# A change to a kernel

A Trainium2 kernel in raw Bass. Each change is traced through the code before it is run; then its result is given, and at the end why.

## The inputs

From the reference program:

~~~python
D_MODEL = 1024
BATCH = 1
SEQ = 1024
DEPTH = 1
DEC_BATCH = 8
DEC_SEQ = 8
PAST_LEN = 8192
PAGE_SIZE = 128
CONV_DIM = D_MODEL // 2
CONV_W = 3
GLA_HEADS = 4
GLA_DK = D_MODEL // 2
GLA_DV = D_MODEL
GLA_HEAD_K = GLA_DK // GLA_HEADS
GLA_HEAD_V = GLA_DV // GLA_HEADS
GLA_GATE_RANK = 16
GLA_GATE_TAU = 16.0
GLA_CHUNK = 16
PEER_HEADS = 8
PEER_NKEYS = 128
PEER_EXPERTS = PEER_NKEYS * PEER_NKEYS
PEER_QDIM = 256
PEER_HALF = PEER_QDIM // 2
PEER_TOPK = 16
PEER_BLOCK = 128
N_MOD = 6
EPS = 1e-6
IN_SIZES = (CONV_DIM, CONV_DIM, CONV_DIM, GLA_DK, GLA_DK, GLA_DV, GLA_DV, D_MODEL, D_MODEL, GLA_GATE_RANK)
W_IN_COLS = sum(IN_SIZES)
kernel_name = "hybrid_conv_gla_peer_decoder_step"
_drawn_inputs = setup_inputs
def setup_inputs(seed: int = 0) -> dict:
    key = jax.random.key(seed)
    ks = jax.random.split(key, 26)
    def nrm(k, shape, scale):
        return jax.random.normal(k, shape, jnp.float32) * scale
    def gain(k, width):
        return 1.0 + nrm(k, (DEPTH, width), 0.05)
    return {
        'x_prompt': nrm(ks[0], (BATCH, SEQ, D_MODEL), 1.0),
        'x_sample': nrm(ks[1], (DEC_BATCH, DEC_SEQ, D_MODEL), 1.0),
        'c_prompt': nrm(ks[2], (BATCH, D_MODEL), 1.0),
        'c_sample': nrm(ks[3], (DEC_BATCH, D_MODEL), 1.0),
        'state_conv': nrm(ks[4], (DEPTH, DEC_BATCH, CONV_W - 1, CONV_DIM), 1.0),
        'state_gla': nrm(ks[5], (DEPTH, DEC_BATCH, GLA_HEADS, GLA_HEAD_K, GLA_HEAD_V), 1.0),
        'norm_mix_pre': gain(ks[6], D_MODEL),
        'norm_mix_post': gain(ks[7], D_MODEL),
        'norm_ffn_pre': gain(ks[8], D_MODEL),
        'norm_ffn_post': gain(ks[9], D_MODEL),
        'w_ada': nrm(ks[10], (DEPTH, D_MODEL, N_MOD * D_MODEL), 0.5 * D_MODEL ** -0.5),
        'b_ada': nrm(ks[11], (DEPTH, N_MOD * D_MODEL), 0.02),
        'w_in': nrm(ks[12], (DEPTH, D_MODEL, W_IN_COLS), D_MODEL ** -0.5),
        'conv_w': nrm(ks[13], (DEPTH, CONV_W, CONV_DIM), CONV_W ** -0.5),
        'conv_b': nrm(ks[14], (DEPTH, CONV_DIM), 0.02),
        'w_alpha': nrm(ks[15], (DEPTH, GLA_GATE_RANK, GLA_DK), GLA_GATE_RANK ** -0.5),
        'b_alpha': nrm(ks[16], (DEPTH, GLA_DK), 0.1),
        'gla_norm_w': gain(ks[17], GLA_DV),
        'w_proj_a': nrm(ks[18], (DEPTH, CONV_DIM, D_MODEL), CONV_DIM ** -0.5),
        'w_proj_b': nrm(ks[19], (DEPTH, GLA_DV, D_MODEL), GLA_DV ** -0.5),
        'w_out': nrm(ks[20], (DEPTH, D_MODEL, D_MODEL), D_MODEL ** -0.5),
        'peer_wq': nrm(ks[21], (DEPTH, D_MODEL, PEER_HEADS * PEER_QDIM), D_MODEL ** -0.5),
        'peer_subkeys': nrm(ks[22], (DEPTH, PEER_HEADS, 2, PEER_NKEYS, PEER_HALF), PEER_HALF ** -0.5),
        'peer_u': nrm(ks[23], (DEPTH, PEER_EXPERTS, D_MODEL), D_MODEL ** -0.5),
        'peer_v': nrm(ks[24], (DEPTH, PEER_EXPERTS, D_MODEL), PEER_HEADS ** -0.5),
    }
def setup_inputs(seed=0):
    import zlib
    import numpy as np
    out = dict(_drawn_inputs(seed))
    spreads = {}
    factors = {'norm_ffn_post': 3.907, 'conv_b': 2.772}
    for name, (base, spread) in spreads.items():
        noise = np.random.default_rng([zlib.crc32(name.encode()), seed]).standard_normal(out[name].shape)
        drawn = base * np.exp(spread * noise) if base else spread * noise
        out[name] = __import__('jax').numpy.asarray(drawn.astype(out[name].dtype))
    for name, factor in factors.items():
        out[name] = (out[name] * factor).astype(out[name].dtype)
    return out
~~~

## The kernel

This version passes the check below. Parts that the changes do not touch are left out, as marked.

~~~python
import numpy as np
import concourse.bass as bass
from concourse import mybir
from concourse.alu_op_type import AluOpType as ALU
from contextlib import ExitStack
F32 = mybir.dt.float32
F32R = mybir.dt.float32r
BF16 = mybir.dt.bfloat16
U32 = mybir.dt.uint32
ACT = mybir.ActivationFunctionType
AX = mybir.AxisListType
P = 128
D = 1024
KD = D // P
SEQ = 1024
NSEQ, LSEQ = 8, 8
T = SEQ + NSEQ * LSEQ
NC = 1 + NSEQ
NT = -(-T // P)
TAIL = T - (NT - 1) * P
# ... lines 21 to 23 left out
CW = 3
# ... lines 25 to 28 left out
PH, NK, TOPK = 8, 128, 16
HK = PH * TOPK
GR = 32
# ... lines 32 to 34 left out
    def __init__(self, eng, sem, base=0):
        self.eng, self.sem, self.base, self.n = eng, sem, base, 0
    def __call__(self, ins, passed=None):
# ... lines 38 to 42 left out
def rows(t):
    return P if t < NT - 1 else TAIL
# ... lines 45 to 64 left out
class Scope:
# ... lines 66 to 75 left out
    def sb(self, name, shape, dt=F32):
        return self.tensors.enter_context(self.nc.sbuf_tensor(f"{self.name}_{name}", shape, dt))
    def ps(self, name, shape):
        return self.tensors.enter_context(self.nc.psum_tensor(f"{self.name}_{name}", shape, F32))
    def sem(self, name):
        self.sems.append(self.nc.alloc_semaphore(f"{self.name}_{name}"))
        return self.sems[-1]
# ... lines 83 to 92 left out
def split(nc, pool, hi, lo, raw, high, low, count):
    nc.gpsimd.tensor_copy(hi, raw).then_inc(high, 1)
    pool.wait_ge(high, count)
    nc.gpsimd.tensor_tensor(lo, raw, hi.bitcast(F32), ALU.subtract).then_inc(low, 1)
def norm_squares(nc, act, s, src, sq, ready=None, chunks=range(KD)):
# ... lines 98 to 116 left out
def norm_sems(sc, tag=""):
# ... lines 118 to 136 left out
        step(nc.vector.scalar_tensor_tensor(out=x[:, k, 0:SEQ], in0=tmp[:, 0:SEQ], scalar=gain[:, k, 0:1],
                                            in1=x[:, k, 0:SEQ], op0=ALU.mult, op1=ALU.add))
        nc.vector.tensor_tensor(x[:, k, SEQ:T], x[:, k, SEQ:T], tmp[:, SEQ:T], ALU.add).then_inc(done, 1)
def condition_phase(nc, A, G):
    with Scope(nc, "cond") as sc:
# ... lines 142 to 157 left out
        sig, silu, w_used, r_out, t_mm, mod_out, own, ready, done, high, low = (sc.sem(n) for n in (
            "sig silu w_used r_out t_mm mod_out own ready done high low").split())
        ns = norm_sems(sc)
        PS = G["PS"]
# ... lines 162 to 249 left out
                step(nc.vector.tensor_tensor(G["gate"][:, n], seg(gate), g(2 * n + 1), ALU.mult))
# ... lines 251 to 253 left out
def heads_phase(nc, A, G):
    with Scope(nc, "gla") as sc:
# ... lines 256 to 258 left out
        h_hi, h_lo, PS = G["h_hi"], G["h_lo"], G["PS"]
# ... lines 260 to 279 left out
        S = sc.sb("S", [P, DV])
# ... lines 281 to 295 left out
        M = {n: sc.sem(n) for n in names}
# ... lines 297 to 299 left out
        tiles = [(t, rows(t), 0 if t < NT - 1 else 1) for t in range(NT)]
# ... lines 301 to 356 left out
                    pool.sem_inc(M["passed"], 1)
# ... lines 358 to 360 left out
            pe.sem_inc(M["r_mm"], 6)
            pe.sem_inc(M["v_mm"], NT)
# ... lines 363 to 439 left out
                    nc.tensor.transpose(PS[:, 5, 0:DK], K[:, LV, :], G["ident"][:, :]).then_inc(M["t_mm"], 1)
# ... lines 441 to 546 left out
        def _(dve):
# ... lines 548 to 555 left out
            with dve.Fori(0, H) as i:
                step = Steps(dve, M["own"], OWN * i + 1)
# ... lines 558 to 632 left out
                for e in range(2):
                    step(nc.vector.tensor_tensor(r[:, e, :], r[:, e, :], sg[:, e, :], ALU.mult))
                    nc.vector.scalar_tensor_tensor(out=o[:, e, :], in0=o[:, e, :], scalar=gnorm[:, bass.ds(2 * i + e, 1)],
                                                   in1=r[:, e, :], op0=ALU.mult, op1=ALU.mult).then_inc(M["normed"], 1)
                dve.wait_ge(M["normed"], 2 * i + 2)
                assert step.n == OWN
class Weights:
    def __init__(self, sc, blocks, used, sources):
# ... lines 641 to 643 left out
        self.high, self.low, self.passed = sc.sem("w_high"), sc.sem("w_low"), sc.sem("w_passed")
        self.landed = [sc.sem(f"w_in{b}") for b in range(blocks)]
    def bring(self, sp, steps, between=None):
        def step(i, later=True):
            for b, src in enumerate(self.sources):
                if later:
                    sp.wait_ge(self.low, self.n * (i - 1) + b + 1)
                nk = src(0).shape[1]
                sp.dma_start(self.raw[:, b, 0:nk], src(i)).then_inc(self.landed[b], 16)
        step(0, later=False)
# ... lines 654 to 657 left out
    def first_highs(self, nc, act):
        for b, src in enumerate(self.sources):
            nk = src(0).shape[1]
            act.wait_ge(self.landed[b], 16)
            nc.scalar.activation(self.hi[:, b, 0:nk], self.raw[:, b, 0:nk], ACT.Copy).then_inc(self.high, 1)
    def first_lows(self, nc, dve):
        for b, src in enumerate(self.sources):
            nk = src(0).shape[1]
            dve.wait_ge(self.high, b + 1)
            nc.vector.tensor_tensor(self.lo[:, b, 0:nk], self.raw[:, b, 0:nk], self.hi[:, b, 0:nk].bitcast(F32),
                                    ALU.subtract).then_inc(self.low, 1)
    def split(self, nc, pool, steps):
        pool.wait_ge(self.low, self.n)
        with pool.Fori(1, steps) as i:
            for b, src in enumerate(self.sources):
                nk = src(0).shape[1]
                pool.wait_ge(self.landed[b], 16 * i + 16)
                sem, first, more = self.used(b)
                pool.wait_ge(sem, more * (i - 1) + first)
                pool.sem_inc(self.passed, 1)
                split(nc, pool, self.hi[:, b, 0:nk], self.lo[:, b, 0:nk], self.raw[:, b, 0:nk], self.high, self.low,
                      self.n * i + b + 1)
# ... lines 680 to 682 left out
def split_inputs(nc, sc, tag, hi, lo, raw, source, chunks):
    slots = raw.shape[1]
    landed = [sc.sem(f"{tag}_in{b}") for b in range(slots)]
    high, low = sc.sem(f"{tag}_high"), sc.sem(f"{tag}_low")
# ... lines 687 to 691 left out
    def highs(act):
        for k in range(chunks):
            act.wait_ge(landed[k % slots], 16 * (k // slots) + 16)
            nc.scalar.activation(hi[:, k, :], raw[:, k % slots, :], ACT.Copy).then_inc(high, 1)
    def lows(dve):
        for k in range(chunks):
            dve.wait_ge(high, k + 1)
            nc.vector.tensor_tensor(lo[:, k, :], raw[:, k % slots, :], hi[:, k, :].bitcast(F32), ALU.subtract).then_inc(low, 1)
    return fetch, highs, lows, low
def conv_phase(nc, A, G):
    with Scope(nc, "conv") as sc:
        NB = 6
        PS = G["PS"]
# ... lines 705 to 711 left out
        small_in, c_mm, h_mm, b_mm, c_out, u_out, b_out, conv_out, own, saved = (sc.sem(n) for n in (
# ... lines 713 to 716 left out
        OPS = 3 + 2 * CW
# ... lines 718 to 732 left out
        def _(pe):
            with pe.Fori(0, CC // 2) as i:
                for n in range(NB):
# ... lines 736 to 742 left out
                    for last in w.project(nc, pe, 2 * i + c, kind, sets(n), G["h_hi"], G["h_lo"]):
                        last.then_inc((c_mm, h_mm, b_mm)[kind], 1)
        @block.scalar
        def _(act):
            act.sem_inc(b_out, 3)
            w.first_highs(nc, act)
            with act.Fori(0, CC // 2) as i:
                for n in (0, 2, 3, 5):
# ... lines 751 to 756 left out
                    for b, (t0, m) in enumerate(TB):
                        act.wait_ge(mm, 6 * i + 3 * c + b + 1)
                        nc.scalar.activation(dst[:, t0:t0 + m], sets(n)[b][:, 0:m], ACT.Copy).then_inc(out, 1)
        @block.vector
        def _(dve):
# ... lines 762 to 767 left out
            with dve.Fori(0, CC // 2) as i:
                step = Steps(dve, own, 2 * OPS * i + 1)
                for c in range(2):
                    ch = bass.ds(2 * i + c, 1)
                    step(nc.vector.tensor_copy(us[:, :, 0:CW - 1], past[:, ch].rearrange("p a s w -> p (a s) w")))
                    for b, (t0, m) in enumerate(TB):
                        dve.wait_ge(h_mm, 6 * i + 3 * c + b + 1)
# ... lines 775 to 795 left out
                    nc.vector.tensor_tensor(a_in[:, ch].rearrange("p a t -> p (a t)"), y[:, :], bg[:, :],
                                            ALU.mult).then_inc(conv_out, 1)
                    dve.wait_ge(conv_out, 2 * i + c + 2)
                    assert step.n == OPS * (c + 1)
def gate_phase(nc, A, G):
    with Scope(nc, "side") as sc:
        PS = G["PS"]
        sig = sc.sb("sig", [P, 2, 2, T])
        mm, out, free = (sc.sem(n) for n in "mm out free".split())
        saved = [sc.sem(f"saved{b}") for b in range(2)]
# ... lines 806 to 843 left out
def merge_phase(nc, A, G):
    with Scope(nc, "merge") as sc:
        PS, merged = G["PS"], G["merged"]
# ... lines 847 to 851 left out
        mm, part, done = (sc.sem(n) for n in "mm part done".split())
        sig_in = sc.sem("sig_in")
# ... lines 854 to 881 left out
        def _(dve):
# ... lines 883 to 885 left out
            with dve.Fori(0, KD) as i:
                dve.wait_ge(sig_in, 16 * i + 16)
                for n in range(2):
                    for b, (t0, m) in enumerate(TB):
                        dve.wait_ge(mm, 6 * i + 3 * n + b + 1)
                        nc.vector.tensor_tensor(parts[:, n, t0:t0 + m], sets(n)[b][:, 0:m], sig[:, n, t0:t0 + m],
                                                ALU.mult).then_inc(part, 1)
                dve.wait_ge(part, 6 * i + 12)
                nc.vector.tensor_tensor(merged[:, bass.ds(i, 1)].rearrange("p a t -> p (a t)"), parts[:, 0, :], parts[:, 1, :],
                                        ALU.add).then_inc(done, 1)
# ... lines 896 to 898 left out
        self.first, self.second, self.n = first, second, n
# ... lines 900 to 902 left out
def out_phase(nc, A, G):
    with Scope(nc, "out") as sc:
        NB = 2
        PS, merged = G["PS"], G["merged"]
# ... lines 907 to 911 left out
        x_in, mm, m_out, own, saved, high, low = (sc.sem(n) for n in "x_in mm m_out own saved high low".split())
        x2_done, h2_done = sc.sem("x2_done"), sc.sem("h2_done")
# ... lines 914 to 948 left out
        def _(act):
            act.sem_inc(m_out, 6)
            for k in range(KD):
                if k == KD // 2:
                    w.first_highs(nc, act)
                nc.scalar.activation(m_hi[:, k, :], merged[:, k, :], ACT.Copy).then_inc(high, 1)
            with act.Fori(0, KD // NB) as i:
                for n in range(NB):
                    for b, (t0, q) in enumerate(TB):
                        act.wait_ge(mm, 6 * i + 3 * n + b + 1)
                        nc.scalar.activation(m[:, bass.ds(2 * i + n, 1), t0:t0 + q].rearrange("p a t -> p (a t)"),
                                             sets(n)[b][:, 0:q], ACT.Copy).then_inc(m_out, 1)
# ... lines 961 to 967 left out
            for k in range(KD):
                act.wait_ge(h2_done, k + 1)
                nc.scalar.activation(m_hi[:, k, :], m[:, k, :], ACT.Copy).then_inc(high, 1)
        @block.vector
        def _(dve):
            step = Steps(dve, own)
            for k in range(KD):
# ... lines 975 to 977 left out
                nc.vector.tensor_tensor(m_lo[:, k, :], merged[:, k, :], m_hi[:, k, :].bitcast(F32),
                                        ALU.subtract).then_inc(low, 1)
# ... lines 980 to 984 left out
def stream_weights(sp, steps, w, w_in, used, sources):
    for b, src in enumerate(sources):
        sp.dma_start(w[:, b, 0:src(0).shape[1]], src(0)).then_inc(w_in[b], 16)
    with sp.Fori(1, steps) as i:
        for b, src in enumerate(sources):
            mm, first, more = used(b)
            sp.wait_ge(mm, more * (i - 1) + first)
            sp.dma_start(w[:, b, 0:src(0).shape[1]], src(i)).then_inc(w_in[b], 16)
def keys_phase(nc, A, G):
    with Scope(nc, "keys") as sc:
        NB = 2
        PS = G["PS"]
# ... lines 997 to 1004 left out
        w_in = [sc.sem(f"w_in{b}") for b in range(NB)]
        sub_in, q_mm, q_out, s_mm, s_out, own, listed, passed, high, low, q_free, passed_pool = (sc.sem(n) for n in (
            "sub_in q_mm q_out s_mm s_out own listed passed high low q_free passed_pool").split())
        kept = sc.sem("kept")
# ... lines 1009 to 1013 left out
        OPS = 5
        @block.sync
        def _(sp):
            stream_weights(sp, PH, w, w_in, lambda b: (low, b + 1, NB), [lambda i, b=b: A["w_query"][2 * i + b] for b in range(NB)])
            sp.wait_ge(listed, 2 * PH + 2)
# ... lines 1019 to 1022 left out
        def _(pe):
            pe.wait_ge(sub_in, 16)
            with pe.Fori(0, PH) as i:
                for n in range(NB):
                    pe.wait_ge(low, NB * i + n + 1)
# ... lines 1028 to 1039 left out
        def _(pool):
            pool.wait_ge(low, NB)
            with pool.Fori(1, PH) as i:
                for n in range(NB):
                    pool.wait_ge(w_in[n], 16 * i + 16)
                    pool.wait_ge(q_free, NB * i + n + 1)
# ... lines 1046 to 1048 left out
        def _(act):
# ... lines 1050 to 1052 left out
            for n in range(NB):
                act.wait_ge(w_in[n], 16)
                nc.scalar.activation(w_hi[:, n], w[:, n], ACT.Copy).then_inc(high, 1)
            with act.Fori(0, PH) as i:
                for n in range(NB):
                    for b, (t0, m) in enumerate(TB):
                        act.wait_ge(q_mm, 6 * i + 3 * n + b + 1)
                        nc.scalar.activation(qT[:, n, t0:t0 + m], sets(n)[b][:, 0:m], ACT.Copy).then_inc(q_out, 1)
                    act.sem_inc(q_free, 1)
                for n in range(NB):
                    act.wait_ge(s_mm, 2 * i + n + 1)
                    act.wait_ge(listed, 2 * i + n + 1)
                    nc.scalar.activation(s1[:, n, 0:NT - 1, :], pairbank(n), ACT.Copy).then_inc(s_out, 1)
                    nc.scalar.activation(s1[0:TAIL, n, NT - 1, :], lone(n), ACT.Copy).then_inc(s_out, 1)
        @block.vector
        def _(dve):
            dve.sem_inc(listed, 2)
            for n in range(NB):
                dve.wait_ge(high, n + 1)
                nc.vector.tensor_tensor(w_lo[:, n], w[:, n], w_hi[:, n].bitcast(F32), ALU.subtract).then_inc(low, 1)
# ... lines 1073 to 1075 left out
            with dve.Fori(0, PH) as i:
                for n in range(NB):
                    step = Steps(dve, own, OPS * (NB * i + n) + 2)
                    dve.wait_ge(s_out, 4 * i + 2 * n + 6)
                    dve.sem_inc(passed, 1)
# ... lines 1081 to 1095 left out
                    for dst, src in ((G["best"], best), (G["place"], place)):
                        last = nc.vector.tensor_copy(dst[:, 0:NT - 1, side, :].rearrange("p t a k -> p t (a k)"), src[:, 0:NT - 1, :])
                        last = nc.vector.tensor_copy(dst[0:TAIL, NT - 1, side, :].rearrange("p a k -> p (a k)"), src[0:TAIL, NT - 1, :])
                    step(last)
                    dve.sem_inc(listed, 1)
def token_order(t):
    groups = rows(t) // GR
    return [(c, j) for c in range(GR) for j in range(groups)]
# ... lines 1104 to 1341 stand in the diff
                sv = best[:, t].rearrange("p (h s) k -> p h s k", s=2)
                si = place[:, t].rearrange("p (h s) k -> p h s k", s=2)
                if part == 0:
                    step(nc.vector.tensor_tensor(sums[:].rearrange("p h (a b) -> p h a b", a=TOPK),
                                                 sv[:, :, 0, :, None].broadcast_to([P, PH, TOPK, TOPK]),
                                                 sv[:, :, 1, None, :].broadcast_to([P, PH, TOPK, TOPK]), ALU.add), M["passed"])
                    for hh in range(PH):
                        last = nc.vector.max(top[:, hh, 0:8], sums[:, hh, :])
                    step(last, M["passed"])
                    for hh in range(PH):
                        nc.vector.max_index(at[:, hh, 0:8], top[:, hh, 0:8], sums[:, hh, :])
                        last = nc.vector.match_replace(sums2[:, hh, :], top[:, hh, 0:8], sums[:, hh, :], LOWEST)
                    step(last, M["passed"])
                if part == 1:
                    for hh in range(PH):
                        last = nc.vector.max(top[:, hh, 8:16], sums2[:, hh, :])
                    step(last, M["passed"])
                    for hh in range(PH):
                        last = nc.vector.max_index(at[:, hh, 8:16], top[:, hh, 8:16], sums2[:, hh, :])
                    step(last)
                    nc.vector.tensor_tensor(diff[:], top[:], top[:, :, 0:1].broadcast_to([P, PH, TOPK]),
                                            ALU.subtract).then_inc(M["d_out"], 1)
                    atf = at[:].rearrange("p h k -> p (h k)")
                    step(nc.vector.tensor_scalar(half[0][:, :], atf, 4, None, ALU.logical_shift_right))
                    step(nc.vector.tensor_scalar(half[1][:, :], atf, TOPK - 1, None, ALU.bitwise_and))
                    for n in range(2):
                        step(nc.vector.tensor_copy(halff[n][:, :], half[n][:, :]))
                if part in (2, 3):
                    n = part - 2
                    step(nc.vector.tensor_tensor(eq, halff[n][:, :, None].broadcast_to([P, HK, TOPK]),
# ... lines 1372 to 1434 stand in the diff
        x, acc = sc.sb("x", [P, KD, T]), sc.sb("acc", [P, KD, T])
        sq = sc.sb("sq", [P, 2, T])
        root, tmp = sc.sb("root", [P, T]), sc.sb("tmp", [P, T])
        x_in, acc_in, own, done, saved = (sc.sem(n) for n in "x_in acc_in own done saved".split())
        ns = norm_sems(sc)
# ... lines 1440 to 1442 left out
        def _(sp):
            sp.dma_start(acc[:], A["peer"]).then_inc(acc_in, 16)
# ... lines 1445 to 1466 left out
        G = {"PS": top.ps("PS", [P, 8, 512])}
# ... lines 1468 to 1490 left out
def blocks_of(w):
    k, n = w.shape
    return np.ascontiguousarray(w.reshape(k // P, P, n // P, P).transpose(2, 1, 0, 3))
def arrange(i):
    i = {k: np.asarray(v) for k, v in i.items()}
    sizes = (D // 2, D // 2, D // 2, H * DK, H * DK, H * DV, H * DV, D, D, RANK)
    cuts = np.cumsum((0,) + sizes)
    part = [i["w_in"][0][:, a:b] for a, b in zip(cuts[:-1], cuts[1:])]
    bg, cg, hin, q, k, v, r, ga, gb = (blocks_of(p) for p in part[:9])
# ... lines 1500 to 1506 stand in the diff
        "ada_bias": chunked(i["b_ada"][0]),
        "gains": chunked(np.concatenate([i["norm_mix_pre"], i["norm_mix_post"], i["norm_ffn_pre"], i["norm_ffn_post"]])),
        "w_ada": i["w_ada"][0].reshape(KD, P, 12, 512).transpose(2, 1, 0, 3),
        "w_low": part[9].reshape(KD, P, RANK).transpose(1, 0, 2),
        "w_alpha": np.concatenate([i["w_alpha"][0], i["b_alpha"]]),
        "gla_norm": chunked(i["gla_norm_w"][0]),
        "seq_rows": seq_rows, "mask_sums": sums, "mask_pairs": pairs,
        "w_heads": np.stack([q, k, v[0::2], v[1::2], r[0::2], r[1::2]], 1),
        "state": i["state_gla"][0].transpose(1, 2, 0, 3),
        "conv_w": chunked(i["conv_w"][0]), "conv_b": chunked(i["conv_b"][0]),
        "conv_state": chunked(i["state_conv"][0]).transpose(0, 3, 1, 2),
        "w_conv": np.stack([cg, hin, bg], 1),
        "w_gate_ab": np.stack([ga, gb], 1),
# ... lines 1520 to 1527 stand in the diff
         "out_gla_p": (H, DK, DV), "out_gla_s": (H, DK, NSEQ, DV)}
_SCRATCH = {"ob": (H, P, 2, T), "a_in": (P, CC, T), "sig": (KD, P, 2, T), "x2": (P, KD, T), "h2": (P, KD, T), "peer": (P, KD, T), "best": (P, NT, 2 * PH, TOPK), "place": (P, NT, 2 * PH, TOPK)}
def kernel(**inputs):
    import concourse.bacc as bacc
    from concourse.bass_utils import run_bass_kernel_spmd
    nc = bacc.Bacc("TRN2", target_bir_lowering=False, num_devices=1)
    arrays, A = {}, {}
    for name, a in arrange(inputs).items():
        arrays[f"in_{name}"] = a
        A[name] = nc.dram_tensor(f"in_{name}", a.shape, F32, kind="ExternalInput").ap()
    for name, shape in _OUTS.items():
        A[name] = nc.dram_tensor(name, shape, F32, kind="ExternalOutput").ap()
    for name, shape in _SCRATCH.items():
        A[name] = nc.dram_tensor(f"scratch_{name}", shape, F32, kind="Internal").ap()
# ... lines 1542 to 1549 left out
~~~

## The check

Each version is built for the chip and then run in the instruction-level simulator with its race detector on. The run must end, and the outputs must be finite and agree with the reference within bounds. A version can fail by a data race, a semaphore race, a deadlock, NaN or inf, wrong values, a read of memory that it has not written, or a refusal by the build. The simulator fills memory that was never written with NaN and refuses most reads of bytes that still belong to an earlier tile.

## Change 1, to the kernel above

~~~diff
--- before.py
+++ after.py
@@ -1104,238 +1104,209 @@
 def gather_phase(nc, A, G):
     with Scope(nc, "peer") as sc:
         PS = G["PS"]
-        NUV, NZ, ND, BT = 11, 3, 4, 4
-        uv = sc.sb("uv", [P, NUV, 2 * D])
+        NU, NV, NZ, BT = 8, 12, 3, 4
+        u, v = sc.sb("u", [P, NU, D]), sc.sb("v", [P, NV, D])
         best, place = sc.sb("best", [P, NT, 2 * PH, TOPK]), sc.sb("place", [P, NT, 2 * PH, TOPK])
         zw = sc.sb("zw", [P, NZ * BT, 2 * GR - 1])
-        dots, ge = sc.sb("dots", [P, ND, BT]), sc.sb("ge", [P, ND, BT])
+        dots, ge, w = sc.sb("dots", [P, 2, HK]), sc.sb("ge", [P, HK]), sc.sb("w", [P, HK])
+        wT = sc.sb("wT", [P, 2, P])
         sums, sums2 = sc.sb("sums", [P, PH, TOPK * TOPK]), sc.sb("sums2", [P, PH, TOPK * TOPK])
         top, at = sc.sb("top", [P, PH, TOPK]), sc.sb("at", [P, PH, TOPK], U32)
         half = [sc.sb(f"half{n}", [P, HK], U32) for n in range(2)]
         halff = [sc.sb(f"halff{n}", [P, HK]) for n in range(2)]
         eq = sums2[:].rearrange("p h (k a) -> p (h k) a", a=TOPK)
-        route = sc.sb("route", [P, 3, HK])
-        routeT = sc.sb("routeT", [P, 2, 3, P])
-        idx = sc.sb("idx", [P, 2, P], U32)
+        pair = sc.sb("pair", [P, 2, HK])
+        gate = sc.sb("gate", [P, 2, HK])
+        expert = sc.sb("expert", [P, HK])
+        idx, idxT = sc.sb("idx", [P, 2, HK], U32), sc.sb("idxT", [P, 3, P], U32)
         diff, total = sc.sb("diff", [P, PH, TOPK]), sc.sb("total", [P, PH])
         h = sc.sb("h", [P, KD, P])
-        first, second = sc.sb("first", [P, KD, P], BF16), sc.sb("second", [P, KD, P])
-        third = sc.sb("third", [P, KD, P], BF16)
-        hp = sc.sb("hp", [P, KD, P // GR, 3, GR], BF16)
-        hT = sc.sb("hT", [3 * GR, 2, P // GR, D], BF16)
-        sel, sel_in = sc.sb("sel", [3 * GR, GR, P], BF16), sc.sb("sel_in", [3 * GR, GR])
-        ident = sc.sb("ident", [P, P], BF16)
+        hT = sc.sb("hT", [P, 2, D])
         y, yT = sc.sb("y", [P, D]), sc.sb("yT", [P, KD, P])
-        names = ("lists_in sel_landed ready zeros own passed d_out e_out r_mm r_out idx_set h_in h_one h_two h_three h_four "
-                 "x_mm x_out spread dotted gelled weighed v_mm y_out y_mm yT_out y_saved").split()
+        names = ("lists_in zeros own passed d_out e_out n_mm n_set idx_set h_in h_mm h_out "
+                 "dotted gelled weighed w_mm w_out spread v_mm y_out y_mm yT_out y_saved").split()
         M = {n: sc.sem(n) for n in names}
-        uv_in = [sc.sem(f"uv_in{b}") for b in range(NUV)]
+        u_in = [sc.sem(f"u_in{b}") for b in range(NU)]
+        v_in = [sc.sem(f"v_in{b}") for b in range(NV)]
         block = sc.block()
-        OPS = 18
+        OPS = 19
         tiles = range(NT)
         order = [token_order(t) for t in tiles]
         before = [sum(len(order[q]) for q in range(t)) for t in tiles]
         per = [len(order[t]) // BT for t in tiles]
         batches = [sum(per[:t]) for t in tiles]
         row = lambda c, j: j * GR + c
+        NB = P // BT
         @block.sync
         def _(sp):
             sp.dma_start(best[:], A["best"]).then_inc(M["lists_in"], 16)
             sp.dma_start(place[:], A["place"]).then_inc(M["lists_in"], 16)
-            sp.dma_start(sel_in[:], A["sel"]).then_inc(M["sel_landed"], 16)
             for t in tiles:
                 if t:
-                    sp.wait_ge(M["h_four"], t)
+                    sp.wait_ge(M["h_mm"], 2 * t)
                 sp.dma_start(h[:, :, 0:rows(t)], A["h2"][:, :, t * P:t * P + rows(t)]).then_inc(M["h_in"], 16)
-                if t:
-                    sp.wait_ge(M["yT_out"], 2 * t)
-                    sp.dma_start(A["peer"][:, :, (t - 1) * P:t * P], yT[:]).then_inc(M["y_saved"], 16)
-            sp.wait_ge(M["yT_out"], 2 * NT)
-            sp.dma_start(A["peer"][:, :, (NT - 1) * P:T], yT[:, :, 0:TAIL]).then_inc(M["y_saved"], 16)
+                if t >= 2:
+                    sp.wait_ge(M["yT_out"], 2 * (t - 1))
+                    sp.dma_start(A["peer"][:, :, (t - 2) * P:(t - 1) * P], yT[:]).then_inc(M["y_saved"], 16)
+            for t in (NT - 2, NT - 1):
+                sp.wait_ge(M["yT_out"], 2 * t + 2)
+                sp.dma_start(A["peer"][:, :, t * P:t * P + rows(t)], yT[:, :, 0:rows(t)]).then_inc(M["y_saved"], 16)
             sp.wait_ge(M["y_saved"], 16 * NT)
         @block.gpsimd
         def _(pool):
             nc.gpsimd.memset(zw[:], 0.0).then_inc(M["zeros"], 1)
-            def remainder(t):
-                m = rows(t)
-                pool.wait_ge(M["h_one"], t + 1)
-                nc.gpsimd.tensor_tensor(second[:, :, 0:m], h[:, :, 0:m], first[:, :, 0:m], ALU.subtract).then_inc(M["h_two"], 1)
-            def last_piece(t):
-                m = rows(t)
-                pool.wait_ge(M["h_three"], t + 1)
-                pool.wait_ge(M["h_two"], t + 1)
-                nc.gpsimd.tensor_tensor(hp[:, :, 0:m // GR, 2, :], second[:, :, 0:m].rearrange("p k (j c) -> p k j c", c=GR),
-                                        third[:, :, 0:m].rearrange("p k (j c) -> p k j c", c=GR),
-                                        ALU.subtract).then_inc(M["h_four"], 1)
-            remainder(0)
-            last_piece(0)
-            for t in tiles:
-                pool.wait_ge(M["idx_set"], t + 1)
-                for i, (c, j) in enumerate(order[t]):
-                    n = before[t] + i
-                    if n >= NUV:
-                        pool.wait_ge(M["v_mm"], (n - NUV) // BT + 1)
-                    nc.gpsimd.indirect_dma_start(out=uv[:, n % NUV, :], out_offset=None, in_=A["uv"],
-                                                 in_offset=bass.IndirectOffsetOnAxis(ap=idx[:, t % 2, row(c, j):row(c, j) + 1], axis=0)
-                                                 ).then_inc(uv_in[n % NUV], 16)
-                    if i == 44 and t + 1 < NT:
-                        remainder(t + 1)
-                    if i == 64 and t + 1 < NT:
-                        last_piece(t + 1)
+            def fetch_u(t, s):
+                n = HK * t + s
+                if n >= NU:
+                    pool.wait_ge(M["dotted"], n - NU + 1)
+                nc.gpsimd.indirect_dma_start(out=u[0:rows(t), n % NU, :], out_offset=None, in_=A["u"],
+                                             in_offset=bass.IndirectOffsetOnAxis(ap=idx[0:rows(t), t % 2, s:s + 1], axis=0)
+                                             ).then_inc(u_in[n % NU], 16)
+            def fetch_v(t, i):
+                c, j = order[t][i]
+                n = before[t] + i
+                if n >= NV:
+                    pool.wait_ge(M["v_mm"], (n - NV) // BT + 1)
+                nc.gpsimd.indirect_dma_start(out=v[:, n % NV, :], out_offset=None, in_=A["v"],
+                                             in_offset=bass.IndirectOffsetOnAxis(ap=idxT[:, t % 3, row(c, j):row(c, j) + 1], axis=0)
+                                             ).then_inc(v_in[n % NV], 16)
+            for t in range(NT + 1):
+                if t < NT:
+                    pool.wait_ge(M["idx_set"], t + 1)
+                    pool.wait_ge(M["n_set"], t + 1)
+                for n in range(P):
+                    if t < NT:
+                        fetch_u(t, n)
+                    if t and n < len(order[t - 1]):
+                        fetch_v(t - 1, n)
         @block.tensor
         def _(pe):
-            def turn(t):
+            def turn(t, e):
                 m = rows(t)
-                pe.wait_ge(M["h_four"], t + 1)
-                pe.wait_ge(M["h_three"], t + 1)
-                for j in range(m // GR):
-                    for e in range(2):
-                        n = 2 * (4 * t + j) + e
-                        pe.wait_ge(M["x_out"], n)
-                        for k in range(KD // 2):
-                            last = nc.tensor.matmul(PS[0:3 * GR, 6, k * P:(k + 1) * P],
-                                                    hp[:, e * KD // 2 + k, j].rearrange("p n c -> p (n c)"), ident[:, :],
-                                                    start=True, stop=True)
-                        last.then_inc(M["x_mm"], 1)
-            def routes(t):
+                pe.wait_ge(M["h_in"], 16 * t + 16)
+                pe.wait_ge(M["h_out"], 2 * (t - 1) + e + 1 if t else 0)
+                for k in range(KD // 2):
+                    last = nc.tensor.transpose(PS[0:m, e, k * P:(k + 1) * P], h[:, e * KD // 2 + k, 0:m], G["ident"][:, :])
+                last.then_inc(M["h_mm"], 1)
+            def names_turned(t):
+                m = rows(t)
                 pe.wait_ge(M["own"], OPS * t + OPS)
-                pe.wait_ge(M["r_out"], t)
-                pe.wait_ge(M["yT_out"], max(2 * (t - 1), 0))
-                for n in range(3):
-                    last = nc.tensor.transpose(PS[:, 7, n * P:(n + 1) * P], route[:, n, :], G["ident"][:, :])
-                last.then_inc(M["r_mm"], 1)
-            def spread(t, i):
-                c, j = order[t][i]
-                n = before[t] + i
-                if n >= 2:
-                    pe.wait_ge(M["dotted"], n - 1)
-                for e in range(2):
-                    last = nc.tensor.matmul(PS[:, 2 * (n % 2) + e, :], sel[:, c, :], hT[:, t % 2, j, e * 512:(e + 1) * 512],
-                                            start=True, stop=True)
-                last.then_inc(M["spread"], 1)
+                pe.wait_ge(M["n_set"], t)
+                nc.tensor.transpose(PS[:, 6, 0:m], expert[0:m, :], G["ident"][0:m, 0:m]).then_inc(M["n_mm"], 1)
+            def weights_turned(t):
+                m = rows(t)
+                pe.wait_ge(M["weighed"], t + 1)
+                pe.wait_ge(M["w_out"], t)
+                nc.tensor.transpose(PS[:, 6, P:P + m], w[0:m, :], G["ident"][0:m, 0:m]).then_inc(M["w_mm"], 1)
             def gathered(t, q):
-                pe.wait_ge(M["weighed"], batches[t] + q + 1)
+                pe.wait_ge(M["spread"], batches[t] + q + 1)
                 if q == 0:
                     pe.wait_ge(M["y_out"], t)
                 for e in range(2):
                     for i in range(BT * q, BT * q + BT):
                         c, j = order[t][i]
                         n = before[t] + i
+                        if e == 0:
+                            pe.wait_ge(v_in[n % NV], 16 * (n // NV) + 16)
                         z = n % (NZ * BT)
                         last = nc.tensor.matmul(PS[j * GR:(j + 1) * GR, 4 + e, :], zw[:, z, GR - 1 - c:2 * GR - 1 - c],
-                                                uv[:, n % NUV, D + e * 512:D + (e + 1) * 512],
+                                                v[:, n % NV, e * 512:(e + 1) * 512],
                                                 start=(c == 0), stop=(c == GR - 1), skip_group_check=True)
                 last.then_inc(M["v_mm"], 1)
-            def back(t):
+            def back(t, e):
                 m = rows(t)
                 pe.wait_ge(M["y_out"], t + 1)
-                pe.wait_ge(M["r_out"], min(t + 2, NT))
-                for e in range(2):
-                    pe.wait_ge(M["yT_out"], 2 * t + e)
-                    for k in range(KD // 2):
-                        last = nc.tensor.transpose(PS[:, 7, k * P:k * P + m], y[0:m, (e * 4 + k) * P:(e * 4 + k + 1) * P],
-                                                   G["ident"][0:m, 0:m])
-                    last.then_inc(M["y_mm"], 1)
-            pe.wait_ge(M["ready"], 2)
-            routes(0)
-            turn(0)
-            pe.wait_ge(M["x_out"], 2 * 4)
-            for t in tiles:
-                for q in range(per[t]):
-                    spread(t, BT * q)
-                    spread(t, BT * q + 1)
-                    if q:
-                        gathered(t, q - 1)
-                    elif t:
-                        gathered(t - 1, per[t - 1] - 1)
-                    spread(t, BT * q + 2)
-                    spread(t, BT * q + 3)
-                    if q == 2 and t:
-                        back(t - 1)
+                pe.wait_ge(M["yT_out"], 2 * (t - 1) + e + 1 if t else 0)
+                for k in range(KD // 2):
+                    last = nc.tensor.transpose(PS[:, (3, 7)[e], k * P:k * P + m], y[0:m, (e * 4 + k) * P:(e * 4 + k + 1) * P],
+                                               G["ident"][0:m, 0:m])
+                last.then_inc(M["y_mm"], 1)
+            names_turned(0)
+            for e in range(2):
+                turn(0, e)
+            for t in range(NT + 1):
+                for q in range(NB):
+                    if t and q == 0:
+                        weights_turned(t - 1)
+                    if t and q < per[t - 1]:
+                        gathered(t - 1, q)
+                    if t > 1 and q in (2, 3):
+                        back(t - 2, q - 2)
                     if t + 1 < NT:
-                        if q == 16:
-                            turn(t + 1)
-                        if q == 26:
-                            routes(t + 1)
-                        if q == per[t] - 1:
-                            pe.wait_ge(M["x_out"], 2 * (4 * (t + 1) + rows(t + 1) // GR))
-            gathered(NT - 1, per[NT - 1] - 1)
-            back(NT - 1)
+                        if q in (8, 10):
+                            turn(t + 1, (q - 8) // 2)
+                        if q == 24:
+                            names_turned(t + 1)
+            for e in range(2):
+                back(NT - 1, e)
         @block.scalar
         def _(act):
-            act.wait_ge(M["sel_landed"], 16)
-            nc.scalar.activation(sel[:], sel_in[:, :, None].broadcast_to([3 * GR, GR, P]), ACT.Copy).then_inc(M["ready"], 1)
-            nc.scalar.activation(ident[:, :], G["ident"][:, :], ACT.Copy).then_inc(M["ready"], 1)
-            def pieces(t):
+            def turned(t, e):
                 m = rows(t)
-                act.wait_ge(M["h_in"], 16 * t + 16)
-                if t:
-                    act.wait_ge(M["x_mm"], 8 * t)
-                nc.scalar.activation(first[:, :, 0:m], h[:, :, 0:m], ACT.Copy)
-                nc.scalar.activation(hp[:, :, 0:m // GR, 0, :], h[:, :, 0:m].rearrange("p k (j c) -> p k j c", c=GR),
-                                     ACT.Copy).then_inc(M["h_one"], 1)
-            def second_piece(t):
-                m = rows(t)
-                act.wait_ge(M["h_two"], t + 1)
-                nc.scalar.activation(third[:, :, 0:m], second[:, :, 0:m], ACT.Copy)
-                nc.scalar.activation(hp[:, :, 0:m // GR, 1, :], second[:, :, 0:m].rearrange("p k (j c) -> p k j c", c=GR),
-                                     ACT.Copy).then_inc(M["h_three"], 1)
-            def turned(t):
-                for j in range(rows(t) // GR):
-                    for e in range(2):
-                        act.wait_ge(M["x_mm"], 2 * (4 * t + j) + e + 1)
-                        nc.scalar.activation(hT[:, t % 2, j, e * 512:(e + 1) * 512], PS[0:3 * GR, 6, :],
-                                             ACT.Copy).then_inc(M["x_out"], 1)
+                act.wait_ge(M["h_mm"], 2 * t + e + 1)
+                if t >= 2:
+                    act.wait_ge(M["dotted"], HK * (t - 1))
+                nc.scalar.activation(hT[0:m, t % 2, e * 512:(e + 1) * 512], PS[0:m, e, :], ACT.Copy).then_inc(M["h_out"], 1)
             def soft(t):
                 act.wait_ge(M["d_out"], t + 1)
                 nc.scalar.activation(diff[:], diff[:], ACT.Exp).then_inc(M["e_out"], 1)
-            def routed(t):
-                act.wait_ge(M["r_mm"], t + 1)
-                nc.scalar.activation(routeT[:, t % 2], PS[:, 7, 0:3 * P].rearrange("p (n t) -> p n t", n=3),
-                                     ACT.Copy).then_inc(M["r_out"], 1)
+            def gelu(t):
+                m = rows(t)
+                act.wait_ge(M["dotted"], HK * (t + 1))
+                act.wait_ge(M["weighed"], t)
+                nc.scalar.activation(ge[0:m, :], dots[0:m, t % 2, :], ACT.Gelu_apprx_tanh).then_inc(M["gelled"], 1)
+            def weights(t):
+                m = rows(t)
+                act.wait_ge(M["w_mm"], t + 1)
+                nc.scalar.activation(wT[:, t % 2, 0:m], PS[:, 6, P:P + m], ACT.Copy).then_inc(M["w_out"], 1)
+            def spread(t, q):
+                n = batches[t] + q
+                if q == 0:
+                    act.wait_ge(M["w_out"], t + 1)
+                if n >= NZ:
+                    act.wait_ge(M["v_mm"], n - NZ + 1)
+                c, j = order[t][BT * q]
+                cs = BT // (rows(t) // GR)
+                z = BT * (n % NZ)
+                nc.scalar.activation(zw[:, z:z + BT, GR - 1].rearrange("p (c j) -> p c j", c=cs),
+                                     wT[:, t % 2, 0:rows(t)].rearrange("p (j c) -> p c j", c=GR)[:, c:c + cs, :],
+                                     ACT.Copy).then_inc(M["spread"], 1)
             def emptied(t):
                 m = rows(t)
                 act.wait_ge(M["v_mm"], batches[t] + per[t])
                 if t:
                     act.wait_ge(M["y_mm"], 2 * t)
                 nc.scalar.activation(y[0:m, :], PS[0:m, 4:6, :].rearrange("p b d -> p (b d)"), ACT.Copy).then_inc(M["y_out"], 1)
-            def returned(t):
+            def returned(t, e):
                 m = rows(t)
-                for e in range(2):
-                    act.wait_ge(M["y_mm"], 2 * t + e + 1)
-                    if t and e == 0:
-                        act.wait_ge(M["y_saved"], 16 * t)
-                    nc.scalar.activation(yT[:, 4 * e:4 * e + 4, 0:m],
-                                         PS[:, 7, :].rearrange("p (k t) -> p k t", k=4)[:, :, 0:m], ACT.Copy).then_inc(M["yT_out"], 1)
-            pieces(0)
-            second_piece(0)
+                act.wait_ge(M["y_mm"], 2 * t + e + 1)
+                if t and e == 0:
+                    act.wait_ge(M["y_saved"], 16 * t)
+                nc.scalar.activation(yT[:, 4 * e:4 * e + 4, 0:m],
+                                     PS[:, (3, 7)[e], :].rearrange("p (k t) -> p k t", k=4)[:, :, 0:m], ACT.Copy).then_inc(M["yT_out"], 1)
+            act.wait_ge(M["zeros"], 1)
             soft(0)
-            routed(0)
-            turned(0)
-            for t in tiles:
-                for q in range(per[t]):
-                    n = batches[t] + q
-                    act.wait_ge(M["dotted"], BT * n + BT)
-                    if n >= ND:
-                        act.wait_ge(M["weighed"], n - ND + 1)
-                    nc.scalar.activation(ge[:, n % ND, :], dots[:, n % ND, :], ACT.Gelu_apprx_tanh).then_inc(M["gelled"], 1)
-                    if q == 0 and t:
-                        emptied(t - 1)
-                    if q == 2 and t:
-                        returned(t - 1)
+            for e in range(2):
+                turned(0, e)
+            for t in range(NT + 1):
+                if t:
+                    gelu(t - 1)
+                    weights(t - 1)
+                    if t > 1:
+                        emptied(t - 2)
+                for q in range(NB):
+                    if t and q < per[t - 1]:
+                        spread(t - 1, q)
+                    if t > 1 and q in (3, 4):
+                        returned(t - 2, q - 3)
                     if t + 1 < NT:
-                        if q == 6:
-                            pieces(t + 1)
-                        if q == 12:
-                            second_piece(t + 1)
-                        if q == 16:
-                            turned(t + 1)
-                        if q == 12:
+                        if q in (9, 11):
+                            turned(t + 1, (q - 9) // 2)
+                        if q == 14:
                             soft(t + 1)
-                        if q == 26:
-                            routed(t + 1)
             emptied(NT - 1)
-            returned(NT - 1)
+            for e in range(2):
+                returned(NT - 1, e)
         @block.vector
         def _(dve):
             def pick(t, part, step):
@@ -1372,63 +1343,54 @@
                                                  G["iota"][:, None, 0:TOPK].broadcast_to([P, HK, TOPK]), ALU.is_equal))
                     e4 = eq.rearrange("p (h k) a -> p h k a", h=PH)
                     step(nc.vector.tensor_tensor(e4, e4, si[:, :, n, None, :].broadcast_to([P, PH, TOPK, TOPK]), ALU.mult))
-                    if n == 0 and t:
-                        dve.wait_ge(M["r_mm"], t)
-                    step(nc.vector.tensor_reduce(route[:, n, :], eq, AX.X, ALU.add))
+                    step(nc.vector.tensor_reduce(pair[:, n, :], eq, AX.X, ALU.add))
                 if part == 3:
                     dve.wait_ge(M["e_out"], t + 1)
                     step(nc.vector.tensor_reduce(total[:, :], diff[:], AX.X, ALU.add))
                     step(nc.vector.reciprocal(total[:, :], total[:, :]))
-                    step(nc.vector.tensor_tensor(route[:, 2, :].rearrange("p (h k) -> p h k", h=PH), diff[:],
+                    step(nc.vector.tensor_tensor(gate[:, t % 2, :].rearrange("p (h k) -> p h k", h=PH), diff[:],
                                                  total[:, :, None].broadcast_to([P, PH, TOPK]), ALU.mult))
-            def places(t):
-                dve.wait_ge(M["r_out"], t + 1)
-                nc.vector.scalar_tensor_tensor(out=idx[:, t % 2, :], in0=routeT[:, t % 2, 0, :], scalar=float(NK),
-                                               in1=routeT[:, t % 2, 1, :], op0=ALU.mult, op1=ALU.add).then_inc(M["idx_set"], 1)
-            def weigh(t, q):
-                n = batches[t] + q
-                dve.wait_ge(M["gelled"], n + 1)
-                if n >= NZ:
-                    dve.wait_ge(M["v_mm"], n - NZ + 1)
-                c, j = order[t][BT * q]
-                cs = BT // (rows(t) // GR)
-                gate = routeT[:, t % 2, 2, 0:rows(t)].rearrange("p (j c) -> p c j", c=GR)[:, c:c + cs, :]
-                z = BT * (n % NZ)
-                nc.vector.tensor_tensor(zw[:, z:z + BT, GR - 1].rearrange("p (c j) -> p c j", c=cs),
-                                        ge[:, n % ND, :].rearrange("p (c j) -> p c j", c=cs), gate,
-                                        ALU.mult).then_inc(M["weighed"], 1)
+                    if t:
+                        dve.wait_ge(M["n_mm"], t)
+                    step(nc.vector.scalar_tensor_tensor(out=expert[:, :], in0=pair[:, 0, :], scalar=float(NK),
+                                                        in1=pair[:, 1, :], op0=ALU.mult, op1=ALU.add))
+                    nc.vector.tensor_copy(idx[:, t % 2, :], expert[:, :]).then_inc(M["idx_set"], 1)
+            def named(t):
+                m = rows(t)
+                dve.wait_ge(M["n_mm"], t + 1)
+                if t >= 3:
+                    dve.wait_ge(M["v_mm"], batches[t - 2])
+                nc.vector.tensor_copy(idxT[:, t % 3, 0:m], PS[:, 6, 0:m]).then_inc(M["n_set"], 1)
+            def weigh(t):
+                m = rows(t)
+                dve.wait_ge(M["gelled"], t + 1)
+                dve.wait_ge(M["w_mm"], t)
+                nc.vector.tensor_tensor(w[0:m, :], ge[0:m, :], gate[0:m, t % 2, :], ALU.mult).then_inc(M["weighed"], 1)
             dve.wait_ge(M["lists_in"], 32)
             step = Steps(dve, M["own"], 0)
             for part in range(4):
                 pick(0, part, step)
             assert step.n == OPS
-            places(0)
-            dve.wait_ge(M["zeros"], 1)
+            named(0)
             for t in tiles:
                 step = Steps(dve, M["own"], OPS * (t + 1))
-                for q in range(per[t]):
-                    for e in range(BT):
-                        n = before[t] + BT * q + e
-                        dve.wait_ge(uv_in[n % NUV], 16 * (n // NUV) + 16)
-                        dve.wait_ge(M["spread"], n + 1)
-                        u = uv[:, n % NUV, 0:D]
-                        d = (batches[t] + q) % ND
-                        if e == 0 and batches[t] + q >= ND:
-                            dve.wait_ge(M["gelled"], batches[t] + q - ND + 1)
-                        nc.vector.tensor_tensor_reduce(u, u, PS[:, 2 * (n % 2):2 * (n % 2) + 2, :].rearrange("p b d -> p (b d)"),
-                                                       1.0, 0.0, ALU.mult, ALU.add, dots[:, d, e:e + 1]).then_inc(M["dotted"], 1)
-                        if e == 0:
-                            if q:
-                                weigh(t, q - 1)
-                            elif t:
-                                weigh(t - 1, per[t - 1] - 1)
+                m = rows(t)
+                for s in range(HK):
+                    n = HK * t + s
+                    if s == 0:
+                        dve.wait_ge(M["h_out"], 2 * t + 2)
+                    dve.wait_ge(u_in[n % NU], 16 * (n // NU) + 16)
+                    nc.vector.tensor_tensor_reduce(u[0:m, n % NU, :], u[0:m, n % NU, :], hT[0:m, t % 2, :],
+                                                   1.0, 0.0, ALU.mult, ALU.add, dots[0:m, t % 2, s:s + 1]).then_inc(M["dotted"], 1)
+                    if s == 1 and t:
+                        weigh(t - 1)
                     if t + 1 < NT:
-                        if q in (3, 8, 13, 18):
-                            pick(t + 1, (q - 3) // 5, step)
-                        if q == 28:
-                            places(t + 1)
+                        if s in (12, 28, 44, 60):
+                            pick(t + 1, (s - 12) // 16, step)
+                        if s == 104:
+                            named(t + 1)
                 assert step.n in (0, OPS)
-            weigh(NT - 1, per[NT - 1] - 1)
+            weigh(NT - 1)
 def final_phase(nc, A, G):
     with Scope(nc, "fin") as sc:
         PS = G["PS"]
@@ -1500,7 +1462,6 @@
     x = np.concatenate([i["x_prompt"].reshape(SEQ, D), i["x_sample"].reshape(NSEQ * LSEQ, D)]).T
     sums, pairs = chunk_masks()
     seq_rows = (np.arange(TAIL)[:, None] // LSEQ == np.arange(NSEQ)[None, :]).astype(np.float32)
-    sel = (np.arange(3 * GR)[:, None] % GR == np.arange(GR)[None, :]).astype(np.float32)
     a = {
         "x": x.reshape(KD, P, T),
         "cond": chunked(np.concatenate([i["c_prompt"], i["c_sample"]])).transpose(0, 2, 1),
@@ -1520,8 +1481,7 @@
         "w_proj_a": blocks_of(i["w_proj_a"][0]), "w_proj_b": blocks_of(i["w_proj_b"][0]),
         "w_out": blocks_of(i["w_out"][0]), "w_query": blocks_of(i["peer_wq"][0]),
         "subkeys": i["peer_subkeys"][0].reshape(2 * PH, NK, P).transpose(2, 0, 1),
-        "uv": np.concatenate([i["peer_u"][0], i["peer_v"][0]], 1),
-        "sel": sel,
+        "u": i["peer_u"][0], "v": i["peer_v"][0],
     }
     return {n: np.ascontiguousarray(v) for n, v in a.items()}
 _OUTS = {"out_y": (P, KD, T), "out_conv_p": (P, CC, CW - 1), "out_conv_s": (P, CC, NSEQ, CW - 1),
~~~

### Trace

1. The hunks, in order.
- Buffers: `uv` becomes `u` [P,8,D] and `v` [P,12,D]. New are `w`, `wT`, `pair`, `gate`, `expert` and a triple `idxT`. `dots` is [P,2,HK], `hT` is [P,2,D], `OPS` goes 18 to 19.
- Sync: `h` reload waits on `h_mm`; the store of tile t-2 is delayed.
- Pool: `fetch_u` and `fetch_v` interleave.
- PE: banks 0, 1 (turn), 6 (names, weights), 4, 5 (sums), 3, 7 (back).
- ACT: gelu per tile, weights, spread, emptied, returned.
- DVE: dots from SBUF `hT`, `named`, `weigh`, the `pick` tail.
- Host: `u` and `v` replace `uv` and `sel`.

2. Space. NT=9, TAIL=64. u+v take 81920 bytes where uv took 90112. With lists 18432, sums 16384, h 4096, hT 8192, y and yT 8192 and the small tiles, the sum is about 152 KB per partition, well under 208 KiB.

3. Does the step count equal 19? Part 0 has 3, part 1 has 1+1+2+2=6, part 2 has 3, part 3 has 3+2+1+1=7. The total is 19, so `assert step.n == OPS` holds. The body of `Steps` is left out.

4. Expert numbers. `expert` is rewritten after `dve.wait_ge(M["n_mm"], t)`, so the transpose of tile t-1 has read it. `names_turned(t)` waits own 19t+19, the count after the expert step. Ids up to 16383 are exact in fp32. `idx[:, t%2]` is overwritten during tile t-1 at s=60; its readers, the gathers of tile t-2, were each awaited through `u_in` by DVE in tile t-2.

5. `idxT`, three slots. `named(3)` overwrites slot 0 after v_mm ≥ batches[1]=32, so all of tile 0 is multiplied, and each multiplication waited `v_in`. Pool reads slot t after `n_set` ≥ t+1. Tail: columns 0:64 are written and `row(c,j)` stays below 64.

6. Ring u: gather n=8 waits dotted ≥ 1; n=1151 waits 1144. DVE waits 16*(n//8)+16. The tail still makes 128 gathers and 128 dots, on 64 partitions, so the counts keep step. Ring v: n=12 waits v_mm ≥ 1; n=1087 waits 1075//4+1=269, the batch that held n=1075. PE waits `v_in` in its e=0 pass, before the e=1 pass reads the same slots.

7. Bank 6 has two writers' uses and readers on two engines. Can names and weights meet? `weights_turned(t)` waits weighed t+1. `weigh(t)` runs at s=1 of tile t+1, behind `named(t+1)` on DVE's FIFO queue, so DVE has read its columns. `names_turned(t+1)` at q=24 follows `gathered(t-1,0)`, which waits `spread`, and ACT's first spread waits `w_out` ≥ t. Thus ACT's read of the weights has ended. `named(t+1)` in turn waits that transpose's `n_mm`. The opening flag of a transpose clears written-bits only after the other half has been consumed. No collision remains.

8. Banks 0 and 1: `turn(t,e)` waits h_out 2(t-1)+e+1, the read of the same bank. `h` is reloaded at h_mm ≥ 2t, after both halves. `turned(t,e)` waits dotted ≥ 128(t-1), the end of tile t-2, the last user of that `hT` half. DVE waits h_out 2t+2 at s=0. The layout gives hT[token, k*128+p], matching the rows of `u`.

9. `dots`, `ge`, `gate`, `w`. `gelu(t)` waits dotted 128(t+1) and weighed t. DVE rewrites dots[t%2] in tile t+2, having waited gelled t+1 in `weigh(t)`, in tile t+1. `gate` of tile t+1 shares its slot with t-1; `weigh(t-1)` at s=1 precedes s=60 on the same queue. `w` is rewritten after w_mm ≥ t. Each closes by its printed wait; for `gate` that is the `e_out` wait in `pick`, since ACT's `soft` waits on `d_out`, which DVE raises after that `weigh`.

10. Spread. Full tile, q=5: c=5, cs=1, four j, tokens 5, 37, 69, 101. Tail, q=5: order index 10 is c=10, cs=2, groups 2: (10,0),(10,1),(11,0),(11,1), the same order as the rearranged views. z=4*(n%3) equals the PE's n%12 base. Reuse waits v_mm ≥ n-2, so batch n-3 is read. `zeros` is awaited by ACT first. `wT` is read after `w_out` ≥ t+1, ACT's own write awaited.

11. Sums and return. `gathered(t,0)` waits y_out ≥ t before restarting banks 4 and 5. `emptied(t)` waits all v_mm of t and y_mm 2t. `back(t,e)` waits y_out t+1 and yT_out 2(t-1)+e+1, the same bank's previous read. `returned(t,0)` waits y_saved 16t. Sync stores tiles 0..6 in its loop and 7, 8 afterwards, each at yT_out 2t+2.

12. Deadlock, middle trip t=4. DVE s=1 needs gelu(3), whose dots are complete; ACT then waits weights_turned(3), which needs that weigh. DVE needs only u slots 0 and 1, the second issued behind `fetch_v(3, 0)`, which waits v_mm ≥ 94, a batch of tile 2. At s=60 DVE waits soft(5), ACT's q=14, after spread(3,14), which needs gathered(3,12) and v up to i=51; pool reaches n=51 with dotted 44 of the tile. Before that PE's turn(5,0) at q=8 needs `h_in` 96; sync waits yT_out 6 (tile 2), returned at q=3 and 4 and turned back at q=2 and 3. At s=104 DVE waits names_turned(5) at q=24, needing v i ≤ 99; the pool can stand at n=112. No cycle appears.

13. Ends. At t=0 pool waits idx_set 1 and n_set 1, which need only pick(0) and names_turned(0); soft(0) needs zeros. At t=9 pool issues 64 v gathers, PE runs 16 batches, weigh(8) waits gelled 9 and w_mm 8, and back(7) sits at q=2,3. The final back(8) waits emptied(8); returned(8) waits y_saved 128, which sync supplies at yT_out 16.

14. Operands. The dot's two SBUF inputs both start at partition 0, so the two-quadrant hang described in the Trainium skill's VectorE page does not arise. Pool touches no PSUM, and PSUM reads go to ACT and DVE. Rows 64..127 of the tail lists are computed as before, but no gather uses them.

15. No fault was found. The riskiest new access is bank 6, shared by names and weights; `pe.wait_ge(M["weighed"], t + 1)` together with the `spread` wait in `gathered` closes it. The forecast is a pass, with residual risk in the unseen helpers.

Verdict before the run: it passes the check (chance of passing: 85 in 100).

### Result

The version passed the check. It also gave the right result on a Trainium2 chip.

## Why change 1 passed

A near version failed with a data race:

~~~text
RaceCondition: Single-core race (core 0)
WRITE(peer_idxT) without proper synchronization with prior op READ(peer_idxT) that updates peer_v_in8 to 144, but this WRITE only waited on peer_v_in8 >= 128 since its last clear or decrement (64 increments before that are not counted).
Prior Instruction I-6664 :  PL DMACopy out=[dt.float32@peer_v_set+8192:[[12288, 128], [1, 1024]]] in=[dt.float32@in_v_set:[[1024, 16384], [1, 1024]], dt.uint32@peer_idxT_set+26:[[256, 128], [1, 1]], R[Pool_last_index_6662]] queue=qPoolDynamic mode=Copy oob_is_err=True cce_op=AluOpType.bypass single_packet=False ant_dge_precooked=False  update:S[peer_v_in8]+=16
[cut]
~~~

From that version to this one:

~~~diff
--- before.py
+++ after.py
@@ -1119,5 +1119,5 @@
         gate = sc.sb("gate", [P, 2, HK])
         expert = sc.sb("expert", [P, HK])
-        idx, idxT = sc.sb("idx", [P, 2, HK], U32), sc.sb("idxT", [P, 2, P], U32)
+        idx, idxT = sc.sb("idx", [P, 2, HK], U32), sc.sb("idxT", [P, 3, P], U32)
         diff, total = sc.sb("diff", [P, PH, TOPK]), sc.sb("total", [P, PH])
         h = sc.sb("h", [P, KD, P])
@@ -1169,5 +1169,5 @@
                     pool.wait_ge(M["v_mm"], (n - NV) // BT + 1)
                 nc.gpsimd.indirect_dma_start(out=v[:, n % NV, :], out_offset=None, in_=A["v"],
-                                             in_offset=bass.IndirectOffsetOnAxis(ap=idxT[:, t % 2, row(c, j):row(c, j) + 1], axis=0)
+                                             in_offset=bass.IndirectOffsetOnAxis(ap=idxT[:, t % 3, row(c, j):row(c, j) + 1], axis=0)
                                              ).then_inc(v_in[n % NV], 16)
             for t in range(NT + 1):
@@ -1359,5 +1359,7 @@
                 m = rows(t)
                 dve.wait_ge(M["n_mm"], t + 1)
-                nc.vector.tensor_copy(idxT[:, t % 2, 0:m], PS[:, 6, 0:m]).then_inc(M["n_set"], 1)
+                if t >= 3:
+                    dve.wait_ge(M["v_mm"], batches[t - 2])
+                nc.vector.tensor_copy(idxT[:, t % 3, 0:m], PS[:, 6, 0:m]).then_inc(M["n_set"], 1)
             def weigh(t):
                 m = rows(t)
~~~

The easiest place to break is `idxT`, because tile t-1's v gathers are still being issued while DVE writes the ids for tile t+1. In the near version `named(t+1)` at `s == 104` wrote slot `(t+1) % 2`, the slot that `fetch_v(t - 1, n)` was reading.

The message fits `n = 104`: 104 % 12 = 8, 16*(104 // 12)+16 = 144, and `order[0][104]` is (26, 0), column 26. The blamed write is likely `named(2)`. PE issues `names_turned(2)` after `gathered(0, 24)`, whose last gather is 99. So the write was ordered only behind `n = 92`, which brings `peer_v_in8` to 128.

The third slot now keeps it right; the new `v_mm` wait repeats an order that `n_mm` already carries, since PE issues `names_turned(t)` after all of tile t-3's `gathered`. `idxT[:, t % 3, ...]` sends the write of `named(t)` to the slot that tile t-3 used. `dve.wait_ge(M["v_mm"], batches[t - 2])` in `named(t)` proves that slot's gathers finished, since PE waits for each `v_in` before the matmul that `v_mm` counts; `named(3)` waits 32, all of tile 0. The rule, that a gather's index read counts as open until the writing engine knows the gather complete, comes from the message; the DMA page agrees that only the full increment signals completion. Three slots without the wait, or the wait alone, were not run.

The trace in hindsight. The forecast was right. Step 5 decided it: it closed the `idxT` reuse by v_mm ≥ 32 and the `v_in` waits behind it. Step 15 ranked bank 6 as riskiest, yet the near run broke at `idxT`.

Step 10 is false at "order index 10 is c=10": for the tail q=5 gives `BT * q` = 20, and index 20 is c=10.

Step 12 is false at "needs gathered(3,12)" and "v up to i=51": `spread(3, 14)` waits v_mm ≥ 108, which ends with `gathered(3, 11)`, so i goes to 47, where pool needs dotted 40 of the tile, not 44. The absence of a cycle stands.

Step 3 leaned on the left-out `Steps` body. The pass settles that doubt and the deadlock question.

To carry over. When gathers of one tile are spread over the next tile's loop, count how many tiles' index slots are live at the moment the next ids are written, and check that the overwrite waits on something that proves the old slot's gathers completed.
